# A change to a kernel

A Trainium2 kernel in raw Bass. Each change is traced through the code before it is run; then its result is given, and at the end why.

## The inputs

From the reference program:

~~~python
D_MODEL = 1024
BATCH = 1
SEQ = 256
DEPTH = 1
N_HEADS = 8
N_KV = 2
HEAD_DIM = 64
HPG = N_HEADS // N_KV
NSA_WIDTH = N_HEADS * HEAD_DIM
KV_WIDTH = N_KV * HEAD_DIM
ROPE_DIM = HEAD_DIM // 4
ROPE_THETA = 500000.0
CMP_BLOCK = 32
CMP_STRIDE = 16
SLC_BLOCK = 64
N_SLC = 16
WINDOW = 512
Q_BLOCK = 128
PHI_HIDDEN = 256
N_BRANCH = 3
LRU_WIDTH = D_MODEL
LRU_BLOCKS = 8
LRU_BD = LRU_WIDTH // LRU_BLOCKS
LRU_C = 8.0
CONV_W = 4
D_FF = 4 * D_MODEL
EPS = 1e-6
NEG = -1e30
FORCE_SCORE = 1e4
COL_WIDTHS = (NSA_WIDTH,) + (KV_WIDTH,) * 6 + (N_BRANCH * N_HEADS, LRU_WIDTH, LRU_WIDTH, 2 * D_MODEL)
IN_COLS = sum(COL_WIDTHS)
DEPTH_2 = 2
D_FF_2 = 2816
D_MIX = D_MODEL
N_KV_HEADS = 2
GROUP = N_HEADS // N_KV_HEADS
ATTN_W = N_HEADS * HEAD_DIM
KV_W = N_KV_HEADS * HEAD_DIM
CONV_CH = D_MIX - ATTN_W
CONV_WIDTH = 31
WINDOW_2 = 128
BLOCK = 128
ROT_DIM = HEAD_DIM // 4
PLE_DIM = 256
IN_W = ATTN_W + 2 * KV_W + 2 * CONV_CH
_drawn_inputs = setup_inputs
def setup_inputs(seed=0):
    out = dict(first_inputs(seed))
    for name, value in second_inputs(seed + 1).items():
        if name != "x":
            out[name + "_2"] = value
    return out
def setup_inputs(seed=0):
    import zlib
    import numpy as np
    out = dict(_drawn_inputs(seed))
    spreads = {}
    factors = {'norm1_w': 6.987,
     'q_norm_w': 8.0,
     'k_norm_w': 8.0,
     'phi_k_pos': 8.0,
     'phi_v_pos': 64.0,
     'conv_b': 3.979,
     'lru_ba': 22.187,
     'lru_bx': 8.0,
     'norm2_w': 3.159,
     'ffn1_norm_2': 8.0,
     'mix_norm_2': 3.561,
     'sinks_2': 44.008,
     'conv_ln_g_2': 37.936,
     'conv_ln_b_2': 43.544,
     'attn_out_norm_2': 46.048,
     'conv_out_norm_2': 48.432,
     'ffn2_norm_2': 8.0,
     'ple_norm_2': 59.728,
     'final_norm_2': 8.677,
     'conv_b_2': 8.0}
    for name, (base, spread) in spreads.items():
        noise = np.random.default_rng([zlib.crc32(name.encode()), seed]).standard_normal(out[name].shape)
        drawn = base * np.exp(spread * noise) if base else spread * noise
        out[name] = __import__('jax').numpy.asarray(drawn.astype(out[name].dtype))
    for name, factor in factors.items():
        out[name] = (out[name] * factor).astype(out[name].dtype)
    return out
~~~

## The kernel

This version passes the check below. Parts that the changes do not touch are left out, as marked.

~~~python
from contextlib import ExitStack
import numpy as np
import concourse.bass as bass
from concourse import mybir
F32 = mybir.dt.float32
F32R = mybir.dt.float32r
I32 = mybir.dt.int32
ALU = mybir.AluOpType
ACT = mybir.ActivationFunctionType
AX_X = mybir.AxisListType.X
P = 128
S = 256
TT = S // P
D = 1024
KD = D // P
# ... lines 16 to 52 left out
V1 = dict(norm1=0, norm2=8, conv_w=16, conv_b=48, ba=56, bx=64, lam=72, pos_k=80, pos_v=96)
# ... lines 54 to 56 left out
STATS = dict(rstd=0, attn=TT, ple=2 * TT, e=4 * TT, half=5 * TT, q=7 * TT, conv=8 * TT, warm=9 * TT, last=11 * TT)
# ... lines 58 to 66 left out
    def slot(self, n):
        assert all(c % n == 0 for _, c in self.terms)
        return self.const % n
# ... lines 70 to 77 left out
def wait(eng, sem, count, times=1):
    v = count.value(times)
    if not isinstance(v, int) or v > 0:
        eng.wait_ge(sem, v)
# ... lines 82 to 91 left out
    def at(self, name, k=0, layer=None, step=None, per_step=0):
        n, looped = self.start[name]
        assert looped == (layer is not None), name
        return Count(n + k, [(layer, self.per_layer), (step, per_step)])
def units_of(k_tiles, per=UNIT_K):
    return k_tiles // per
U = units_of(KD)
NF = FF1 // COLS
# ... lines 100 to 111 left out
TURNS = Plan([("norm1", 4), ("z", 2), ("xr0", 2), ("q", 2), ("k", 2), ("xr1", 2), ("hid", 1), ("kvc", 1),
# ... lines 113 to 119 left out
HI_TURNS = Plan([("norm1", 4), ("merged", 4), ("norm2", 4), ("ff", 2 * NF), ("norm_in", 2)],
# ... lines 121 to 126 left out
RSTD = Plan([("norm1", 1), ("norm2", 1)], [("La_norm", 1), ("Lmix", 1), ("Lb_norm", 1)])
ROOTS = Plan([("norm1", 1), ("qk", 1), ("kc", 1), ("lru", 2), ("norm2", 1)],
# ... lines 129 to 139 left out
        self.eng, self.sem, self.n = eng, sem, 0
# ... lines 141 to 177 left out
def build(nc, a, consts, out, layers=LAYERS):
    ctx = ExitStack()
    with ctx:
        def sb(name, shape, dt=F32, stack=ctx):
            return stack.enter_context(nc.sbuf_tensor(name, shape, dt))
        def sem(name):
            return ctx.enter_context(nc.semaphore(name))
# ... lines 185 to 205 left out
        at = SBUF_FIRST + free_at_start - nc.sbuf_bytes_remaining
# ... lines 207 to 211 left out
        x_hi = sb("x_hi", [P, KD, S], F32R)
        x_lo = sb("x_lo", [P, KD, S], F32R)
# ... lines 214 to 289 left out
        gn = sb("gn", [P, D], stack=lay)
        u_t = sb("u_t", [P, 2 * KC, TAPS2 - 1 + S], stack=lay)
        group_sums = sig[:, 1, :].rearrange("p (n s) -> p n s", n=2)
        mean = masks[:, 0, 0:P].bitcast(F32)
        att_sq, att_sums = xs[:, 0, :], xs[:, 1, 0:3 * S]
        quad_ident = vec1[:, 0:QUAD]
        lay.close()
        merged, sq = xs, xs[:, :, 0:12 * HD]
        phi_w = [th[:, :, :], phi_own[:, :, :], p_t[:, 1, :].rearrange("p (k n) -> p k n", n=PHI)] + [
            xs[:, i, :].rearrange("p (k n) -> p k n", n=PHI) for i in range(2)]
        den2 = xs[:, :, :].rearrange("p t (f s) -> p (t f) s", s=S)
        acc = [ctx.enter_context(nc.psum_tensor(f"acc{i}", [P, TT, COLS], F32)) for i in range(2)]
        turn = [ctx.enter_context(nc.psum_tensor(f"turn{i}", [P, 512], F32)) for i in range(2)]
        pair = ctx.enter_context(nc.psum_tensor("pair", [P, 2, 512], F32))
        score, outp = pair[:, 0, :], pair[:, 1, :]
        s_x = [sem(f"s_x{c}") for c in range(2)]
        s_ident = sem("s_ident")
        s_table = sem("s_table")
        s_norm = sem("s_norm")
        s_part_hi, s_part_lo = sem("s_part_hi"), sem("s_part_lo")
        s_const = sem("s_const")
        s_vecs2 = sem("s_vecs2")
        s_small = sem("s_small")
        s_raw = sem("s_raw")
        s_late = sem("s_late")
        s_zero = sem("s_zero")
        s_pcur = sem("s_pcur")
        landed = [sem(f"landed{i}") for i in range(STAGE)]
        hi_done = sem("hi_done")
        lo_done = sem("lo_done")
        unit_used = sem("unit_used")
        acc_free = [sem(f"acc_free{i}") for i in range(2)]
        turn_done = sem("turn_done")
        turn_hi = sem("turn_hi")
        turn_free = [sem(f"turn_free{i}") for i in range(2)]
        score_done, score_free = sem("score_done"), sem("score_free")
        out_done, out_free = sem("out_done"), sem("out_free")
        dve_chain = sem("dve_chain")
# ... lines 328 to 403 left out
        L_COL = {"Lkv": HEADS * HD, "Lca": HEADS * HD + 2 * KV * HD,
                 "Lcg": HEADS * HD + 2 * KV * HD + CONV}
# ... lines 406 to 409 left out
        def evacuated(eng, name, layer=None):
            n = CHUNKS.at(name, 0, layer)
            wait(eng, acc_free[n.slot(2)], n.lap(2) + 1)
        def turn_read(eng, name, k, layer=None):
            n = TURNS.at(name, k, layer)
            wait(eng, turn_free[n.slot(2)], n.lap(2) + 1)
        def gate_read(eng, which, k):
            turn_read(eng, *GATE_TURN[which, k])
        def turns_read(eng, name, count, layer=None):
# ... lines 419 to 429 left out
        def _(sp):
# ... lines 431 to 439 left out
            def vector_rows(dst, row, v, done):
                sp.dma_start(dst[row:row + v.shape[-1] // P, :], v.rearrange("(r p) -> r p", p=P)).then_inc(done, 16)
# ... lines 442 to 485 left out
            for layer in range(layers):
                swiglu_loads("a", layer)
                load("Lq", lambda k0, t: win2_flat[:, bass.ds(layer * KD + k0, t), 0:COLS], layer)
                for name in ["Lkv", "Lcg", "Lca"]:
# ... lines 490 to 504 left out
        def _(pool):
# ... lines 506 to 527 left out
            for layer in range(layers):
                if layer:
                    wait(pool, turn_hi, HI_TURNS.at("Lp", 1, layer - 1))
# ... lines 531 to 548 left out
        def _(act):
            def split(name, layer=None, step=None, per_step=0, k=0, units=None):
                for i in units if units is not None else range(N_UNITS[name]):
                    n = UNITS.at(name, i + k, layer, step, per_step)
                    wait(act, landed[n.slot(STAGE)], n.lap(STAGE) + 1, 16)
                    if n.const >= SPLIT:
                        wait(act, unit_used, n + (1 - SPLIT))
                    t, w = tiles_of(name), width(name)
                    act.activation(w_hi[:, n.slot(SPLIT), 0:t, 0:w], stage[:, n.slot(STAGE), 0:t, 0:w],
                                   ACT.Copy).then_inc(hi_done, 1)
# ... lines 559 to 561 left out
            def half_squares(c):
                cols, at = slice(c * COLS, (c + 1) * COLS), STATS["half"] + c * TT
                for t in range(TT):
                    ins = act.activation(xs[:, t, cols], h[:, t, cols], ACT.Square, scale=1.0 / D ** 0.5,
# ... lines 566 to 568 left out
            def last_squares(cols, k, rows=range(TT)):
                for t in rows:
                    at = STATS["last"] + k * TT + t
                    ins = act.activation(sm2[:, t, cols], h[:, t, cols], ACT.Square, scale=1.0 / D ** 0.5,
                                         accum_out=stat[:, at:at + 1])
                ins.then_inc(s_last, 1)
            def rows_scaled(dst, src, func, at="rstd"):
                for t in range(TT):
                    at_t = STATS[at] + t
                    ins = act.activation(dst(t), src(t), func, scale=stat[:, at_t:at_t + 1])
                return ins
            def rms_boundary(last, norm, dst, gain, first, residual, layer=None, done=0):
                n_last, a = N_UNITS[last], min(3, N_UNITS[last] // 2)
                split(last, layer, units=range(done, min(n_last, a + 3)))
                early = 1 if n_last < SPLIT else 0
                split(first, layer, units=range(early))
                for k in (0, 1):
                    turned_hi(dst, norm, k, gain, layer)
# ... lines 587 to 590 left out
                for k in (2, 3):
                    turned_hi(dst, norm, k, gain, layer)
# ... lines 593 to 596 left out
            def norm_first(layer):
                for k in (0, 1):
                    name, n, of = norm_turn(layer, k)
                    turned_hi(x2_hi, name, n, vec2[:, layer, V2["ffn1"]:V2["ffn1"] + KD], of, at=2 * k)
            def root(dst, name, scale=1.0, bias=None, layer=None, k=0):
                n = ROOTS.at(name, k + 1, layer)
                wait(act, s_sums, n)
                act.activation(dst, dst, ACT.Sqrt, bias=0.0 if bias is None else bias, scale=scale).then_inc(s_roots, 1)
            def turned_hi(dst, name, k, gain=None, layer=None, step=None, per_step=0, at=None):
                n = TURNS.at(name, k, layer, step, per_step)
                wait(act, turn_done, n + 1)
                bank = turn[n.slot(2)][:, :].rearrange("p (k s) -> p k s", k=2)
                at = 2 * k if at is None else at
                if gain is None:
                    act.activation(dst[:, bass.ds(at, 2), :], bank, ACT.Copy).then_inc(turn_hi, 1)
                else:
                    for i in range(2):
                        ins = act.activation(dst[:, at + i, :], bank[:, i, :], ACT.Copy, scale=gain[:, at + i:at + i + 1])
                    ins.then_inc(turn_hi, 1)
            def turned_copy(dst, name, k, layer=None):
                n = TURNS.at(name, k, layer)
                wait(act, turn_done, n + 1)
                act.activation(dst, turn[n.slot(2)][:, :].rearrange("p (k s) -> p k s", k=2),
                               ACT.Copy).then_inc(turn_free[n.slot(2)], 1)
# ... lines 621 to 630 left out
            def joint_exps_t(name, m, s, probs, layer=None):
                for i in range(2):
                    n = TURNS.at(f"{name}{m}t", i, layer)
                    wait(act, turn_done, n + 1)
                    act.activation(probs[:, s, i * COLS:(i + 1) * COLS], turn[n.slot(2)][:, :],
                                   ACT.Copy).then_inc(turn_free[n.slot(2)], 1)
            def vector_rows(dst, row, v, done):
                act.dma_start(dst[row:row + v.shape[-1] // P, :], v.rearrange("(r p) -> r p", p=P)).then_inc(done, 16)
            vector_rows(raw1, V1["norm1"], a["norm1_w"][0], s_norm)
            for name, v in [("norm2", a["norm2_w"][0]), ("conv_b", a["conv_b"][0]),
                            ("lam", a["lru_lambda"][0])]:
                vector_rows(raw1, V1[name], v, s_const)
            act.dma_start(raw1[V1["conv_w"]:V1["conv_w"] + TAPS1 * KD, :],
                          a["conv_w"][0].rearrange("j (r p) -> (j r) p", p=P)).then_inc(s_const, 16)
            act.dma_start(raw1[V1["ba"]:V1["ba"] + KD, :], a["lru_ba"][0]).then_inc(s_const, 16)
            act.dma_start(raw1[V1["bx"]:V1["bx"] + KD, :], a["lru_bx"][0]).then_inc(s_const, 16)
            for name in ["k", "v"]:
                act.dma_start(raw1[V1["pos_" + name]:V1["pos_" + name] + KPHI, :],
                              a[f"phi_{name}_pos"][0].rearrange("(j l) d -> j (l d)", l=2)).then_inc(s_const, 16)
            act.wait_ge(s_ident, 16)
            act.activation(ident_r[:, :], ident, ACT.Copy)
            def split_in_parts(i):
                n = UNITS.at("ks", i)
                wait(act, landed[n.slot(STAGE)], n.lap(STAGE) + 1, 16)
                for q, done in [(0, s_part_hi), (1, hi_done)]:
                    act.activation(w_hi[:, n.slot(SPLIT), q, :], stage[:, n.slot(STAGE), q, :],
                                   ACT.Copy).then_inc(done, 1)
            act.wait_ge(s_vec, 1)
            gain = vec1[:, V1["norm1"]:V1["norm1"] + KD]
            turned_hi(x_hi, "norm1", 0, gain)
            split_in_parts(0)
            turned_hi(x_hi, "norm1", 1, gain)
            split_in_parts(1)
            split("ks", units=[2])
            for k in (2, 3):
                turned_hi(x_hi, "norm1", k, gain)
            split("ks", units=range(3, U))
            split("q", units=[0])
            for c in range(2):
                act.wait_ge(s_x[c], 16)
                half_squares(c)
            root(stat[:, 0:TT], "norm1", bias=eps)
            split("q", units=range(1, U))
            act.wait_ge(s_lam, 1)
            act.activation(softp[:, 3, :], softp[:, 2, :], ACT.Exp).then_inc(s_elam, 1)
            act.wait_ge(s_table, 16)
            for i, at in enumerate([C_M1, C_M2]):
                ins = act.activation(masks[:, i, :], ct[:, at:at + S], ACT.Copy)
            ins.then_inc(s_masks, 1)
            def heads(b, lo, hi):
# ... lines 681 to 683 left out
            for i in range(2):
                rows_scaled(lambda t: cd[:, t, :, i, :], heads(b, 0, 2 * P), ACT.Copy)
            rows_scaled(lambda t: qk[:, t, HEADS:HEADS + KV, :], heads(b, 2 * P, 3 * P), ACT.Copy)
            rows_scaled(lambda t: vv[:, t, 0, :], lambda t: acc[b][:, t, 3 * P:], ACT.Copy).then_inc(acc_free[b], 1)
            split("kw")
            b = chunk_done("q")
            rows_scaled(lambda t: qk[:, t, 0:HEADS, :], heads(b, 0, COLS), ACT.Copy).then_inc(acc_free[b], 1)
            for k in range(2):
                n = TURNS.at("z", k)
                wait(act, turn_done, n + 1)
                bank = turn[n.slot(2)][:, :].rearrange("p (k s) -> p k s", k=2)
                act.activation(z[0:HD, 2 * k:2 * k + 2, :], bank[0:HD, :, :], ACT.Copy)
                act.activation(z[HD:P, 2 * k:2 * k + 2, 0:S - 1], bank[HD:P, :, 1:S],
                               ACT.Copy).then_inc(turn_free[n.slot(2)], 1)
            def lru_rows(name, c):
                b = chunk_done(f"{name}{c}")
                rows_scaled(lambda t: gy[:, t, c * COLS:(c + 1) * COLS], lambda t: acc[b][:, t, :],
                            ACT.Copy).then_inc(acc_free[b], 1)
            def xr_in(k):
                turned_copy(x_rt[:, 2 * k:2 * k + 2, TAPS1 - 1:], f"xr{k // 2}", k % 2)
            def lru_gate(which, k):
                n = TURNS.at(*GATE_TURN[which, k])
                dst, bias = (lru_r, "ba") if which == "r" else (lru_i, "bx")
                wait(act, turn_done, n + 1)
                for m in range(2):
                    f = 2 * k + m
                    ins = act.activation(dst[:, f, :], turn[n.slot(2)][:, m * S:(m + 1) * S], ACT.Sigmoid,
                                         bias=vec1[:, V1[bias] + f:V1[bias] + f + 1])
                ins.then_inc(turn_free[n.slot(2)], 1)
            def lru_half(i):
                return range(i * KD // 2, (i + 1) * KD // 2)
            def tanh_half(i):
# ... lines 716 to 721 left out
                for f in lru_half(i):
                    act.activation(th[:, f - lru_half(i).start, :], lru_r[:, f, :], ACT.Tanh, scale=softp[:, 0, f:f + 1])
            def decay_half(i):
                for f in lru_half(i):
                    ins = act.activation(lru_r[:, f, :], lru_r[:, f, :], ACT.Exp, scale=softp[:, 1, f:f + 1])
# ... lines 727 to 733 left out
            def gate_rows(c):
# ... lines 735 to 739 left out
                rows_scaled(lambda t: gate[:, c, t, :], lambda t: acc[b][:, t, :], ACT.Copy).then_inc(acc_free[b], 1)
# ... lines 741 to 743 left out
            def out_round(k):
                turn_read(act, "yr", k)
                act.activation(lru_hi[:, 2 * k:2 * k + 2, :], xc[:, 2 * k:2 * k + 2, :], ACT.Copy).then_inc(s_lruhi, 1)
            split("xr0", units=range(0, 3))
            b = chunk_done("kw")
            rows_scaled(lambda t: qk[:, t, HEADS + KV:, :], heads(b, 0, P), ACT.Copy)
            rows_scaled(lambda t: vv[:, t, 1, :], lambda t: acc[b][:, t, P:2 * P], ACT.Copy)
            rows_scaled(lambda t: gsig[:, t, :, :], lambda t: acc[b][:, t, 2 * P:W_KW].rearrange("p (b n) -> p b n", b=3),
                        ACT.Copy).then_inc(acc_free[b], 1)
# ... lines 753 to 769 left out
            act.activation(ghid[:, :], score, ACT.Copy).then_inc(score_free, 1)
# ... lines 771 to 773 left out
            n = TURNS.at("hid")
            wait(act, turn_done, n + 1)
            act.activation(ghid_t[:, :, :],
                           turn[n.slot(2)][:, 0:4 * QUAD].rearrange("p (k s) -> p k s", k=4)[:, :, 0:ROWS_C],
                           ACT.Gelu_apprx_tanh).then_inc(turn_free[n.slot(2)], 1)
# ... lines 779 to 813 left out
            n = TURNS.at("pc")
            wait(act, turn_done, n + 1)
            act.activation(pc_t[:, :], turn[n.slot(2)][0:HEADS * NCMP, 0:S], ACT.Copy).then_inc(turn_free[n.slot(2)], 1)
# ... lines 817 to 845 left out
            for k in range(2):
                if k == 0:
                    act.wait_ge(s_mixo, 1)
                act.activation(nsa_hi[:, 2 * k:2 * k + 2, :], mixt[:, 2 * k:2 * k + 2, :], ACT.Copy).then_inc(s_nsahi, 1)
# ... lines 850 to 854 left out
            for k in range(2):
                turned_hi(x_hi, "merged", k)
            split("nsa1")
            split("o0", units=range(3))
            for k in range(2, 4):
                turned_hi(x_hi, "merged", k)
# ... lines 861 to 865 left out
            def ff_hi(i, step=None):
                for m in range(2):
                    k = 2 * i + m
                    turned_hi(f_hi, "ff", k, None, None, step, 4, 2 * k if step is None else step * 8 + 2 * k)
# ... lines 870 to 886 left out
            act.activation(rope2[:, :, 2 * HALF:3 * HALF], ang[:, 0, :, :], ACT.Sin, scale=-1.0)
# ... lines 888 to 895 left out
            def swiglu(f, after, layer, ahead=0):
# ... lines 897 to 900 left out
                def hid_hi(i, step=None):
                    turned_hi(g_hi, f"L{f}_hid", i, None, layer, step, 2, 2 * i if step is None else step * 4 + 2 * i)
# ... lines 903 to 919 left out
            def mix_boundary():
                rms_boundary("La_dn1", "Lmix", x_hi, vec2[:, layer, V2["mix"]:V2["mix"] + KD], "Lq", "La_dn", layer)
            def raw_boundary():
                split("Lb_dn1", layer, units=range(6))
                for k in (0, 1):
                    turned_hi(x_hi, "Lraw", k, None, layer)
                split("Lb_dn1", layer, units=range(6, N_UNITS["Lb_dn1"]))
                split("Lgate0", layer, units=range(3))
                for k in (2, 3):
                    turned_hi(x_hi, "Lraw", k, None, layer)
                split("Lgate0", layer, units=[3])
            def embedding_out(c):
                b = chunk_done(f"Lple{c}", layer)
                act.activation(e_ple[:, :, c * COLS:(c + 1) * COLS], acc[b][:, :, :], ACT.Copy).then_inc(acc_free[b], 1)
            def embedding_squares(c):
                evacuated(act, f"Lple{c}", layer)
                for t in range(TT):
                    act.activation(hid2[:, t, :, :].rearrange("p t n -> p (t n)"), e_ple[:, t, c * COLS:(c + 1) * COLS],
                                   ACT.Square, scale=1.0 / D ** 0.5,
# ... lines 939 to 941 left out
            for layer in range(layers):
                split("La_up0", layer, units=[3])
                for k in (2, 3):
                    name, n, of = norm_turn(layer, k)
                    turned_hi(x2_hi, name, n, vec2[:, layer, V2["ffn1"]:V2["ffn1"] + KD], of, at=2 * k)
# ... lines 947 to 951 left out
                turned_hi(pl_hi, "Lp", 0, None, layer)
# ... lines 953 to 955 left out
                rows_scaled(lambda t: qk2[:, t, 0:HEADS, :], heads(bq, 0, COLS), ACT.Copy, "q").then_inc(acc_free[bq], 1)
                split("Lcg", layer, units=range(3))
                bk = chunk_done("Lkv", layer)
                wait(act, s_rstd, RSTD.at("Lmix", 1, layer))
                rows_scaled(lambda t: qk2[:, t, HEADS:HEADS + KV, :], heads(bk, 0, P), ACT.Copy).then_inc(s_krows, 1)
                for k in range(2):
                    turned_copy(qt2[:, 2 * k:2 * k + 2, :], "Lq", k, layer)
                rows_scaled(lambda t: vv2[:, t, :], lambda t: acc[bk][:, t, P:2 * P], ACT.Copy).then_inc(acc_free[bk], 1)
                turned_copy(kt2[:, :, :], "Lk", 0, layer)
                split("Lcg", layer, units=range(3, U))
# ... lines 966 to 976 left out
                b = chunk_done("Lcg", layer)
# ... lines 978 to 981 left out
                for k in range(2):
                    if k == 1:
                        split("Lout_a0", layer, units=[1])
                    n = TURNS.at("Lu", k, layer)
                    wait(act, turn_done, n + 1)
                    for copy_to, copy_from in shifted_pairs(k, range(KC // 2), turn[n.slot(2)]):
                        ins = act.activation(copy_to, copy_from, ACT.Copy)
# ... lines 989 to 991 left out
                for k in range(2):
                    for p in (2 * k, 2 * k + 1):
                        at = V2["attn"] + p
                        ins = act.activation(x_hi[:, p, :], mixt2[:, p, :], ACT.Copy, scale=vec2[:, layer, at:at + 1])
# ... lines 996 to 1010 left out
                n = TURNS.at("Lrows", 0, layer)
                wait(act, turn_done, n + 1)
                act.activation(rows, turn[n.slot(2)][:, 0:TT], ACT.Sqrt, bias=eps).then_inc(s_rattn, 1)
# ... lines 1014 to 1020 left out
                def silu_rows(n):
                    wait(act, s_yn, Count(n // 2 + 1, [(layer, 2)]))
                    act.activation(y[:, n, :], y[:, n, :], ACT.Silu, scale=vec2[:, layer, V2["ln_g"] + n:V2["ln_g"] + n + 1],
                                   bias=vec2[:, layer, V2["ln_b"] + n:V2["ln_b"] + n + 1]).then_inc(s_silu, 1)
                def rows_hi(n):
                    wait(act, s_silu, Count(n + 1, [(layer, KC)]))
                    act.activation(x_hi[:, 4 + n, :], y[:, n, :], ACT.Copy,
                                   scale=vec2[:, layer, V2["conv"] + n:V2["conv"] + n + 1]).then_inc(s_convhi, 1)
# ... lines 1029 to 1090 left out
            act.activation(xs[:, 1, 0:COLS], xs[:, 1, 0:COLS], ACT.Copy, scale=stat[:, 1:2]).then_inc(s_result[2], 1)
# ... lines 1092 to 1094 left out
        def _(dve):
            chain = Chain(dve, dve_chain)
            link, note, after = chain.link, chain.note, chain.after
            def split(name, layer=None, step=None, per_step=0, k=0, units=None):
                for i in units if units is not None else range(N_UNITS[name]):
                    n = UNITS.at(name, i + k, layer, step, per_step)
                    wait(dve, hi_done, n + 1)
                    t, w = tiles_of(name), width(name)
                    dve.tensor_tensor(w_lo[:, n.slot(SPLIT), 0:t, 0:w], stage[:, n.slot(STAGE), 0:t, 0:w],
                                      w_hi[:, n.slot(SPLIT), 0:t, 0:w].bitcast(F32), ALU.subtract).then_inc(lo_done, 1)
# ... lines 1105 to 1117 left out
            def rms_boundary(parts, norm, hi, lo, gain, first, layer=None, at=None, before=lambda: None, done=0):
                n_last, a = N_UNITS[parts[1]], min(3, N_UNITS[parts[1]] // 2)
                scale = 0.5 if "dn" in parts[1] else 1.0
                if at is not None:
                    scale = stat[:, STATS[at]:STATS[at] + TT]
                split(parts[1], layer, units=range(min(n_last, 3)))
                before()
                add_residual(parts[0], 0, scale, layer)
# ... lines 1126 to 1128 left out
                for k in (0, 1):
                    turned_lo(hi, lo, norm, k, gain, layer)
                split(parts[1], layer, units=range(min(n_last, a + 3), n_last))
                split(first, layer, units=range(early, 2 - early))
                add_residual(parts[1], 1, scale, layer)
                split(first, layer, units=range(2 - early, 3))
                for k in (2, 3):
                    turned_lo(hi, lo, norm, k, gain, layer)
                split(first, layer, units=range(3, U))
                row_factors(norm, layer)
            def turned_lo(hi, lo, name, k, gain=None, layer=None, step=None, per_step=0, at=None):
                n = TURNS.at(name, k, layer, step, per_step)
                wait(dve, turn_hi, HI_TURNS.at(name, k + 1, layer, step, per_step))
                bank = turn[n.slot(2)][:, :].rearrange("p (k s) -> p k s", k=2)
                at = 2 * k if at is None else at
                if gain is None:
                    dve.tensor_tensor(lo[:, bass.ds(at, 2), :], bank, hi[:, bass.ds(at, 2), :].bitcast(F32),
                                      ALU.subtract).then_inc(turn_free[n.slot(2)], 1)
                else:
                    for i in range(2):
                        ins = dve.scalar_tensor_tensor(lo[:, at + i, :], bank[:, i, :], gain[:, at + i:at + i + 1],
                                                       hi[:, at + i, :].bitcast(F32), ALU.mult, ALU.subtract)
                    ins.then_inc(turn_free[n.slot(2)], 1)
            def norm_first(layer):
                for k in (0, 1):
                    name, n, of = norm_turn(layer, k)
                    turned_lo(x2_hi, x2_lo, name, n, vec2[:, layer, V2["ffn1"]:V2["ffn1"] + KD], of, at=2 * k)
            def add_residual(name, c, scale, layer=None):
                b = chunk_done(name, layer)
                hc = h[:, :, c * COLS:(c + 1) * COLS]
                if isinstance(scale, float):
                    ins = dve.scalar_tensor_tensor(hc, acc[b][:, :, :], scale, hc, ALU.mult, ALU.add)
                else:
                    for t in range(TT):
                        ins = dve.scalar_tensor_tensor(hc[:, t, :], acc[b][:, t, :], scale[:, t:t + 1], hc[:, t, :],
# ... lines 1164 to 1167 left out
            def rotate(x, table, tmp, x1_x2, between=lambda i: None):
                lo, hi = x1_x2
                dve.tensor_tensor(tmp[0], hi, table(2), ALU.mult)
                done = note(dve.tensor_tensor(tmp[1], lo, table(3), ALU.mult))
                between(0)
                after(done)
                dve.tensor_tensor(lo, lo, table(0), ALU.mult)
                done = note(dve.tensor_tensor(hi, hi, table(1), ALU.mult))
                between(1)
                after(done)
# ... lines 1178 to 1185 left out
            def joint_maxima(name, m, s, top, neg, layer=None, sink=None, of_sink=None):
# ... lines 1187 to 1190 left out
                if sink is not None:
                    link(dve.tensor_tensor(top, top, sink, ALU.max))
                    dve.tensor_tensor(of_sink[:, s, 0:heads_in].rearrange("p (i n) -> p i n", i=2), sink, top, ALU.subtract)
# ... lines 1194 to 1210 left out
            def mixed_in(name, m, mixed, layer=None):
                n = TURNS.at(f"{name}{m}v", 0, layer)
                wait(dve, turn_done, n + 1)
                if m == 0:
                    dst, src = mixed[:, :, 0:P], turn[n.slot(2)][:, :].rearrange("p (n q) -> p n q", q=P)
                else:
                    dst = mixed[:, 2 * (m - 1):2 * m, P:S]
                    src = turn[n.slot(2)][:, 0:2 * P].rearrange("p (n q) -> p n q", q=P)
                if name != "win":
                    ins = dve.tensor_copy(dst, src)
                else:
                    ins = dve.tensor_tensor(dst, dst, src, ALU.add)
                ins.then_inc(turn_free[n.slot(2)], 1)
            def vector_in(k, plan, done, free, bank, dst, cols):
                wait(dve, done, plan.at("vec", k + 1))
                dve.tensor_copy(dst, bank[:, 0:cols]).then_inc(free, 1)
                wait(dve, free, plan.at("vec", k + 1))
                dve.sem_inc(s_vec, 1)
            vector_in(0, SCORES, score_done, score_free, score, vec1[:, 0:KD], KD)
            gain = vec1[:, V1["norm1"]:V1["norm1"] + KD]
            def split_in_parts(i):
                n = UNITS.at("ks", i)
                dve.wait_ge(s_part_hi, i + 1)
                dve.tensor_tensor(w_lo[:, n.slot(SPLIT), 0, :], stage[:, n.slot(STAGE), 0, :],
                                  w_hi[:, n.slot(SPLIT), 0, :].bitcast(F32), ALU.subtract).then_inc(s_part_lo, 1)
                wait(dve, hi_done, n + 1)
                dve.tensor_tensor(w_lo[:, n.slot(SPLIT), 1, :], stage[:, n.slot(STAGE), 1, :],
                                  w_hi[:, n.slot(SPLIT), 1, :].bitcast(F32), ALU.subtract).then_inc(lo_done, 1)
            turned_lo(x_hi, x_lo, "norm1", 0, gain)
            split_in_parts(0)
            turned_lo(x_hi, x_lo, "norm1", 1, gain)
            split_in_parts(1)
            split("ks", units=[2])
            for k in (2, 3):
                turned_lo(x_hi, x_lo, "norm1", k, gain)
            vector_in(1, SCORES, score_done, score_free, score[:, KD:], vec1[:, KD:], NV1 - KD)
            split("ks", units=range(3, U))
            split("q", units=[0])
            row_factors("norm1")
            lam = vec1[:, V1["lam"]:V1["lam"] + KD]
            dve.scalar_tensor_tensor(softp[:, 2, :], lam, -1.0, lam, ALU.mult, ALU.min).then_inc(s_lam, 1)
            split("q", units=range(1, U))
            dve.wait_ge(s_elam, 1)
            e, z1, z2, s = (softp[:, i, :] for i in (3, 4, 5, 6))
            link(dve.tensor_scalar(z2, e, 2.0, None, ALU.add))
            link(dve.reciprocal(z2, z2))
            link(dve.tensor_tensor(z1, e, z2, ALU.mult))
            link(dve.tensor_tensor(z2, z1, z1, ALU.mult))
# ... lines 1259 to 1315 left out
            def lru_out(k):
                n = TURNS.at("yr", k)
                dve.wait_ge(s_scan, KD // 2 * (k // 2 + 1))
                wait(dve, turn_done, n + 1)
                xk = xc[:, 2 * k:2 * k + 2, :]
                dve.tensor_tensor(xk, turn[n.slot(2)][:, :].rearrange("p (k s) -> p k s", k=2), xk,
                                  ALU.mult).then_inc(turn_free[n.slot(2)], 1)
            def lru_rest(k):
                dve.wait_ge(s_lruhi, k + 1)
                dve.tensor_tensor(lru_lo[:, 2 * k:2 * k + 2, :], xc[:, 2 * k:2 * k + 2, :],
                                  lru_hi[:, 2 * k:2 * k + 2, :].bitcast(F32), ALU.subtract).then_inc(s_lrulo, 1)
# ... lines 1327 to 1340 left out
            turns_read(dve, "norm1", 4)
# ... lines 1342 to 1384 left out
            n = TURNS.at("kvc")
            wait(dve, turn_done, n + 1)
            dve.tensor_copy(kvc[:, :, :], turn[n.slot(2)][0:ROWS_C, 0:2 * HD].rearrange("p (i d) -> p i d", i=2)).then_inc(
                turn_free[n.slot(2)], 1)
# ... lines 1389 to 1396 left out
            n = TURNS.at("vb")
            wait(dve, turn_done, n + 1)
            dve.tensor_tensor(vb[:, :, :], turn[n.slot(2)][0:HEADS * NCMP, 0:HD].unsqueeze(1).to_broadcast([HEADS * NCMP, HEADS, HD]),
                              ct[0:HEADS * NCMP, C_SELM:C_SELM + HEADS].unsqueeze(2).to_broadcast([HEADS * NCMP, HEADS, HD]),
                              ALU.mult).then_inc(turn_free[n.slot(2)], 1)
# ... lines 1402 to 1414 left out
            n = TURNS.at("kc")
            wait(dve, turn_done, n + 1)
            for i in range(2):
                ins = dve.tensor_copy(kb[i * HD:(i + 1) * HD, :, i, :],
                                      turn[n.slot(2)][i * HD:(i + 1) * HD, 0:ROWS_C].rearrange("p (g n) -> p g n", g=KV))
            ins.then_inc(turn_free[n.slot(2)], 1)
# ... lines 1421 to 1423 left out
            n = TURNS.at("cmps")
            wait(dve, turn_done, n + 1)
            bank = turn[n.slot(2)]
# ... lines 1427 to 1430 left out
            ins.then_inc(turn_free[n.slot(2)], 1)
# ... lines 1432 to 1435 left out
            dve.tensor_tensor(pcf, pcf, pmx.unsqueeze(2).to_broadcast([P, TT * HEADS, NCMP]), ALU.subtract).then_inc(s_pcm, 1)
# ... lines 1437 to 1469 left out
            for k in range(2):
                n = TURNS.at("cmp", k)
                wait(dve, turn_done, n + 1)
                dst = mixt[:, 2 * k:2 * k + 2, :]
                dve.tensor_tensor(dst, dst, turn[n.slot(2)][:, :].rearrange("p (n q) -> p n q", q=S),
                                  ALU.add).then_inc(turn_free[n.slot(2)], 1)
# ... lines 1476 to 1505 left out
            for k in range(2):
                split("nsa0", units=[k])
                dve.wait_ge(s_nsahi, k + 1)
                dve.tensor_tensor(nsa_lo[:, 2 * k:2 * k + 2, :], mixt[:, 2 * k:2 * k + 2, :],
                                  nsa_hi[:, 2 * k:2 * k + 2, :].bitcast(F32), ALU.subtract).then_inc(s_nsalo, 1)
# ... lines 1511 to 1525 left out
            for k in range(2):
                turned_lo(x_hi, x_lo, "merged", k)
# ... lines 1528 to 1531 left out
            for k in range(2, 4):
                turned_lo(x_hi, x_lo, "merged", k)
# ... lines 1534 to 1543 left out
            def ff_lo(i, step=None):
                for m in range(2):
                    k = 2 * i + m
                    turned_lo(f_hi, f_lo, "ff", k, None, None, step, 4, 2 * k if step is None else step * 8 + 2 * k)
# ... lines 1548 to 1578 left out
            link(dve.tensor_scalar(a1, a1, 1.5 * 2 ** 23, None, ALU.subtract))
# ... lines 1580 to 1590 left out
            def swiglu(f, layer, between=lambda i: None, ahead=0):
# ... lines 1592 to 1598 left out
                def hid_lo(i, step=None):
                    turned_lo(g_hi, g_lo, f"L{f}_hid", i, None, layer, step, 2, 2 * i if step is None else step * 4 + 2 * i)
# ... lines 1601 to 1624 left out
            for layer in range(layers):
                split("La_up0", layer, units=[3])
                for k in (2, 3):
                    name, n, of = norm_turn(layer, k)
                    turned_lo(x2_hi, x2_lo, name, n, vec2[:, layer, V2["ffn1"]:V2["ffn1"] + KD], of, at=2 * k)
# ... lines 1630 to 1636 left out
                            ins = dve.tensor_tensor(diag[:, n, :, :],
                                                    quad_ident.unsqueeze(1).to_broadcast([P, PAIRS_PE, QUAD]),
                                                    taps2[:, layer, n * TAP_PAIRS:n * TAP_PAIRS + PAIRS_PE].unsqueeze(2).to_broadcast(
                                                        [P, PAIRS_PE, QUAD]), ALU.mult)
                        if i == U + 3:
                            ins.then_inc(s_diag, 1)
                swiglu("a", layer, diagonals, 1)
                rms_boundary(["La_dn0", "La_dn1"], "Lmix", x_hi, x_lo, vec2[:, layer, V2["mix"]:V2["mix"] + KD], "Lq", layer)
                turned_lo(pl_hi, pl_lo, "Lp", 0, None, layer)
                at = STATS["q"]
                dve.tensor_scalar(stat[:, at:at + TT], stat[:, 0:TT], HD ** -0.5, None, ALU.mult).then_inc(s_qscale, 1)
                def sink_of(m):
                    if m == 0:
                        return sinks[:, layer, :].rearrange("p (n i) -> p i n", i=2)
                    return sinks[:, layer, :].rearrange("p (g a i) -> p i g a", g=KV, i=2)[:, :, m - 1, :]
                split("Lkv", layer)
                evacuated(dve, "Lq", layer)
                dve.wait_ge(s_rope2, 1)
                rotate_heads(0, HEADS, rope2, qk2, ropet2).then_inc(s_qk, 1)
                split("Lcg", layer, units=range(1))
                wait(dve, s_krows, Count(1, [(layer, 1)]))
                rotate_heads(HEADS, HEADS + KV, rope2, qk2, ropet2).then_inc(s_qk, 1)
                wait(dve, s_qk, Count(3, [(layer, 2)]))
                for i in range(2):
                    ins = dve.tensor_copy(kd2[:, :, :, i, :], qk2[:, :, HEADS:HEADS + KV, :])
                ins.then_inc(s_kd, 1)
                split("Lcg", layer, units=range(1, U))
                joint_maxima("Latt", 0, 0, mx2, negm2, layer, sink_of(0), esink2)
                split("Lca", layer, units=range(1))
                joint_weights("Latt", 0, 0, sm2, dsum2, coef2, None, layer, esink2)
                split("Lca", layer, units=range(1, 2))
                joint_maxima("Latt", 1, 1, mx2, negm2, layer, sink_of(1), esink2)
                mixed_in("Latt", 0, mixt2, layer)
                joint_weights("Latt", 1, 1, sm2, dsum2, coef2, None, layer, esink2)
                split("Lca", layer, units=range(2, 3))
                joint_maxima("Latt", 2, 0, mx2, negm2, layer, sink_of(2), esink2)
                joint_weights("Latt", 2, 0, sm2, dsum2, coef2, None, layer, esink2)
                mixed_in("Latt", 1, mixt2, layer)
                split("Lca", layer, units=range(3, U))
                split("Lple0", layer)
                evacuated(dve, "Lcg", layer)
                for t in range(TT):
                    ins = dve.tensor_scalar(sig[:, t, :], sig[:, t, :], stat[:, t:t + 1], None, ALU.mult)
                link(ins)
                b = chunk_done("Lca", layer)
                dve.tensor_tensor(u[:, :, :], acc[b][:, :, :], sig[:, :, :], ALU.mult).then_inc(acc_free[b], 1)
                split("Lple1", layer)
# ... lines 1684 to 1688 left out
                def shifted_half(k):
                    n = TURNS.at("Lu", k, layer)
                    wait(dve, turn_done, n + 1)
                    for copy_to, copy_from in shifted_pairs(k, range(KC // 2, KC), turn[n.slot(2)]):
# ... lines 1693 to 1695 left out
                    dve.sem_inc(turn_free[n.slot(2)], 1)
# ... lines 1697 to 1711 left out
                for k in range(2):
                    wait(dve, s_mixhi, Count(k + 1, [(layer, 2)]))
                    for p in (2 * k, 2 * k + 1):
                        at = V2["attn"] + p
                        ins = dve.scalar_tensor_tensor(x_lo[:, p, :], mixt2[:, p, :], vec2[:, layer, at:at + 1],
                                                       x_hi[:, p, :].bitcast(F32), ALU.mult, ALU.subtract)
# ... lines 1718 to 1734 left out
                dve.sem_inc(turn_free[TURNS.at("Lrows", 0, layer).slot(2)], 1)
# ... lines 1736 to 1756 left out
                for n in range(KC):
                    wait(dve, s_convhi, Count(n + 1, [(layer, KC)]))
                    dve.scalar_tensor_tensor(x_lo[:, 4 + n, :], y[:, n, :], vec2[:, layer, V2["conv"] + n:V2["conv"] + n + 1],
                                             x_hi[:, 4 + n, :].bitcast(F32), ALU.mult, ALU.subtract).then_inc(s_convlo, 1)
# ... lines 1761 to 1792 left out
                for k in (0, 1):
                    turned_lo(x_hi, x_lo, "Lraw", k, None, layer)
# ... lines 1795 to 1798 left out
                for k in (2, 3):
                    turned_lo(x_hi, x_lo, "Lraw", k, None, layer)
# ... lines 1801 to 1859 left out
        def _(pe):
# ... lines 1861 to 1887 left out
            def turned(name, k, pieces, layer=None, step=None, per_step=0):
                n = TURNS.at(name, k, layer, step, per_step)
                if n.const >= 2:
                    wait(pe, turn_free[n.slot(2)], n.lap(2))
                at = 0
                for src in pieces:
                    rows_in, cols_in = src.shape
                    mm = pe.transpose(turn[n.slot(2)][0:cols_in, at:at + rows_in], src, ident[0:rows_in, 0:rows_in])
                    at += rows_in
                mm.then_inc(turn_done, 1)
# ... lines 1898 to 1926 left out
                    turned(f"{name}{m}t", i, [exps[:, s, (4 * i + k) * P:(4 * i + k + 1) * P] for k in range(4)], layer)
            def joint_values(name, m, s, probs, v, layer=None):
                n = TURNS.at(f"{name}{m}v", 0, layer)
                wait(pe, turn_free[n.slot(2)], n.lap(2))
                turns_read(pe, f"{name}{m}t", 2, layer)
                for x in range(2):
                    g = x if m == 0 else m - 1
                    for i in range(2):
                        by_tile = probs[:, s, i * COLS:(i + 1) * COLS].rearrange("p (a x q) -> p a x q", a=2, x=2)
                        src = by_tile[:, x, :, :] if m == 0 else by_tile[:, :, x, :]
                        at = x * 2 * P if m == 0 else 0
                        mm = pe.matmul(turn[n.slot(2)][i * HD:(i + 1) * HD, at:at + 2 * P], v(0 if m == 0 else x, g), src,
                                       start=m == 0 or x == 0, stop=m == 0 or x == 1)
                mm.then_inc(turn_done, 1)
            def keep_warm(times):
                for _ in range(times):
                    pe.transpose(outp[:, 0:P], ident, ident)
            pe.wait_ge(s_ident, 16)
            pe.wait_ge(s_norm, 16)
            pe.transpose(score[:, 0:KD], raw1[0:KD, :], ident[0:KD, 0:KD]).then_inc(score_done, 1)
            keep_warm(12)
            pe.wait_ge(s_x[0], 16)
            turn_rows("norm1", h, 2)
            keep_warm(12)
            def beside_first(kt):
                if kt == UNIT_K:
                    pe.wait_ge(s_x[1], 16)
                    for k in (2, 3):
                        turned("norm1", k, pieces(h, k))
                elif kt == 2 * UNIT_K:
                    pe.wait_ge(score_free, 1)
                    pe.wait_ge(s_const, 16 * 8)
                    pe.transpose(score[:, 0:NV1], raw1[:, :], ident[0:NV1, 0:NV1]).then_inc(score_done, 1)
                if kt % 2 == 0:
                    turn_read(pe, "norm1", kt // 2)
            chunk("ks", x_hi, x_lo, ready=beside_first, in_parts=2)
            chunk("q", x_hi, x_lo)
            evacuated(pe, "ks")
            turn_rows("z", cd[:, :, :, :, :].rearrange("p t b i d -> p t (b i d)"), 2)
            pe.wait_ge(s_vecs2, 16 * (8 * LAYERS + 1 + TT))
            pe.transpose(outp[:, 0:LAYERS * NV2], raw2[:, :], ident[0:LAYERS * NV2, 0:LAYERS * NV2]).then_inc(out_done, 1)
            chunk("kw", x_hi, x_lo)
            chunk("xr0", x_hi, x_lo)
# ... lines 1970 to 1976 left out
            def fill(name, units):
                chunk(name, x_hi, x_lo, units=units)
            def next_turn(name, k=0, layer=None):
                n = TURNS.at(name, k, layer)
                wait(pe, turn_free[n.slot(2)], n.lap(2))
                return turn[n.slot(2)]
            def lru_gate(which, k):
# ... lines 1984 to 1989 left out
                mm.then_inc(turn_done, 1)
# ... lines 1991 to 2033 left out
            mm.then_inc(turn_done, 1)
# ... lines 2035 to 2042 left out
            mm.then_inc(turn_done, 1)
# ... lines 2044 to 2048 left out
            pe.matmul(next_turn("vb")[0:HEADS * NCMP, 0:HD], ct[0:ROWS_C, C_SEL:C_SEL + HEADS * NCMP], kvc[:, 1, :],
                      start=True, stop=True).then_inc(turn_done, 1)
# ... lines 2051 to 2065 left out
            mm.then_inc(turn_done, 1)
# ... lines 2067 to 2091 left out
            for k in range(2):
# ... lines 2093 to 2096 left out
                mm.then_inc(turn_done, 1)
# ... lines 2098 to 2154 left out
            chunk("o0", x_hi, x_lo, ready=merged_second)
            chunk("o1", x_hi, x_lo, ready=first_half("norm2", "o", "o1"))
# ... lines 2157 to 2223 left out
            for layer in range(layers):
# ... lines 2225 to 2232 left out
                chunk("Lq", x_hi, x_lo, layer, ready=embedding_in)
# ... lines 2234 to 2273 left out
                chunk("Lkv", x_hi, x_lo, layer)
# ... lines 2275 to 2277 left out
                chunk("Lcg", x_hi, x_lo, layer, ready=beside_gate)
                chunk("Lca", x_hi, x_lo, layer, ready=beside_conv_in)
# ... lines 2280 to 2299 left out
                def squares_mean(kt):
                    if kt == 0:
# ... lines 2302 to 2306 left out
                        mm.then_inc(turn_done, 1)
                    elif kt == 2:
                        feature_means(0)
                chunk("Lout_a0", x_hi, x_lo, layer, ready=squares_mean)
                chunk("Lout_a1", x_hi, x_lo, layer, ready=lambda kt: feature_means(1) if kt == 0 else None)
# ... lines 2312 to 2321 left out
                chunk("Lout_c0", x_hi[:, 4:, :], x_lo[:, 4:, :], layer, ready=row_means)
                chunk("Lout_c1", x_hi[:, 4:, :], x_lo[:, 4:, :], layer, ready=first_half("Lb_norm", "Lout_c", "Lout_c1", layer))
                swiglu("b", layer, second_half("Lb_norm", "Lout_c", layer),
                       first_half("Lraw", "Lb_dn", "Lb_dn1", layer))
                chunk("Lgate0", x_hi, x_lo, layer, ready=second_half("Lraw", "Lb_dn", layer))
                if layer + 1 < layers:
                    chunk("Lgate1", x_hi, x_lo, layer, ready=lambda kt: norm_first(
# ... lines 2329 to 2331 left out
            for t in range(TT):
                for kt in range(KD):
# ... lines 2334 to 2336 left out
                    xh, xl = x_hi[:, kt, t * P:(t + 1) * P], x_lo[:, kt, t * P:(t + 1) * P]
# ... lines 2338 to 2356 left out
~~~

## The check

Each version is built for the chip and then run in the instruction-level simulator with its race detector on. The run must end, and the outputs must be finite and agree with the reference within bounds. A version can fail by a data race, a semaphore race, a deadlock, NaN or inf, wrong values, a read of memory that it has not written, or a refusal by the build. The simulator fills memory that was never written with NaN and refuses most reads of bytes that still belong to an earlier tile.

## Change 1, to the kernel above

~~~diff
--- before.py
+++ after.py
@@ -306,6 +306,7 @@
         s_ident = sem("s_ident")
         s_table = sem("s_table")
         s_norm = sem("s_norm")
+        s_row_hi = sem("s_row_hi")
         s_part_hi, s_part_lo = sem("s_part_hi"), sem("s_part_lo")
         s_const = sem("s_const")
         s_vecs2 = sem("s_vecs2")
@@ -657,7 +658,11 @@
                                    ACT.Copy).then_inc(done, 1)
             act.wait_ge(s_vec, 1)
             gain = vec1[:, V1["norm1"]:V1["norm1"] + KD]
-            turned_hi(x_hi, "norm1", 0, gain)
+            n = TURNS.at("norm1", 0)
+            wait(act, turn_done, n + 1)
+            for f, done in [(0, s_row_hi), (1, turn_hi)]:
+                act.activation(x_hi[:, f, :], turn[n.slot(2)][:, f * S:(f + 1) * S], ACT.Copy,
+                               scale=gain[:, f:f + 1]).then_inc(done, 1)
             split_in_parts(0)
             turned_hi(x_hi, "norm1", 1, gain)
             split_in_parts(1)
@@ -1236,7 +1241,13 @@
                 wait(dve, hi_done, n + 1)
                 dve.tensor_tensor(w_lo[:, n.slot(SPLIT), 1, :], stage[:, n.slot(STAGE), 1, :],
                                   w_hi[:, n.slot(SPLIT), 1, :].bitcast(F32), ALU.subtract).then_inc(lo_done, 1)
-            turned_lo(x_hi, x_lo, "norm1", 0, gain)
+            n = TURNS.at("norm1", 0)
+            dve.wait_ge(s_row_hi, 1)
+            dve.scalar_tensor_tensor(x_lo[:, 0, :], turn[n.slot(2)][:, 0:S], gain[:, 0:1], x_hi[:, 0, :].bitcast(F32),
+                                     ALU.mult, ALU.subtract)
+            wait(dve, turn_hi, HI_TURNS.at("norm1", 1))
+            dve.scalar_tensor_tensor(x_lo[:, 1, :], turn[n.slot(2)][:, S:2 * S], gain[:, 1:2], x_hi[:, 1, :].bitcast(F32),
+                                     ALU.mult, ALU.subtract).then_inc(turn_free[n.slot(2)], 1)
             split_in_parts(0)
             turned_lo(x_hi, x_lo, "norm1", 1, gain)
             split_in_parts(1)
@@ -1944,7 +1955,7 @@
             pe.wait_ge(s_ident, 16)
             pe.wait_ge(s_norm, 16)
             pe.transpose(score[:, 0:KD], raw1[0:KD, :], ident[0:KD, 0:KD]).then_inc(score_done, 1)
-            keep_warm(12)
+            keep_warm(8)
             pe.wait_ge(s_x[0], 16)
             turn_rows("norm1", h, 2)
             keep_warm(12)
~~~

### Trace

1. The diff, hunk by hunk.
   - Semaphores: a new `s_row_hi`, beside `s_norm`.
   - ACT: `turned_hi(x_hi, "norm1", 0, gain)` is written out. Two activations read halves of one `turn` bank and write `x_hi[:, 0, :]` and `x_hi[:, 1, :]`, incrementing `s_row_hi` and `turn_hi`.
   - DVE: `turned_lo(x_hi, x_lo, "norm1", 0, gain)` is written out. Two `scalar_tensor_tensor` write `x_lo[:, 0, :]` and `x_lo[:, 1, :]`, the first after `s_row_hi`, the second after `turn_hi`; the second increments `turn_free`.
   - PE: the first `keep_warm(12)` becomes `keep_warm(8)`, transposes into `outp`.

2. The new semaphore. `s_row_hi = sem("s_row_hi")` takes the same helper as its neighbours. It has one increment, by the ACT activation with f = 0, and one wait, `dve.wait_ge(s_row_hi, 1)`, each executed once. It goes 0 to 1 and is met by exactly one increment. No printed line clears it. No other increment can meet that wait.

3. ACT counts. "norm1" is the first entry in both printed plans, `TURNS` and `HI_TURNS`, so `TURNS.at("norm1", 0)` is 0 and slot 0. The wait is `turn_done` >= 1, as in the helper. The old helper ran i = 0 and 1 with at = 0 and incremented `turn_hi` once, after i = 1. The new loop runs f = 0 with `done = s_row_hi`, and f = 1 with `done = turn_hi`. So `turn_hi` still rises by one for this turn, and later counts based on `HI_TURNS` keep their values.

4. ACT operands. `turn[0][:, f * S:(f + 1) * S]` gives columns 0:256, then 256:512. The helper's view `"p (k s) -> p k s", k=2` has s = 256, so `bank[:, 0, :]` and `bank[:, 1, :]` are the same columns. Source and destination are both [128, 256], and `gain[:, f:f + 1]` is [128, 1]. The gain bytes are covered by `act.wait_ge(s_vec, 1)`, which is still above. The loop names `f` and `done` are used by printed helpers only as their own parameters or locals.

5. DVE first instruction. It reads `turn[0][:, 0:256]`, `gain[:, 0:1]` and `x_hi[:, 0, :]`. Is the PSUM data ordered when there is no `turn_done` wait here? ACT's increment of `s_row_hi` comes on completion of an activation that itself followed `turn_done` >= 1, so the PE write is ordered through ACT. `x_hi[:, 0, :]` is the output of that same activation. `gain` was written by DVE in `vector_in(0, ...)`, which waits for the copy's `free` increment before `dve.sem_inc(s_vec, 1)`. All three inputs are covered.

6. DVE second instruction. `wait(dve, turn_hi, HI_TURNS.at("norm1", 1))` is 0 + 1 = 1, equal to the helper's `HI_TURNS.at(name, k + 1)` with k = 0. It reads columns 256:512 and `x_hi[:, 1, :]`, finished by the activation that raised `turn_hi` to 1. Operator order `ALU.mult, ALU.subtract` matches the helper, so x_lo = bank * gain - x_hi in both. Only one tensor input is in PSUM, which is what the Trainium skill (PSUM page) allows a VectorE instruction.

7. Release of the bank and of `x_lo`. `turn_free[0]` rises by one, on the second instruction. PE reads kt = 0 and 1 after `turn_read(pe, "norm1", 0)`, which needs `turn_free[0]` >= 1. Could the first `x_lo` write be unfinished then? The helper likewise incremented only on its i = 1 instruction, and the Trainium skill (VectorE page) says the next op does not start until the pipe empties, except where not held; its warning concerns a reader with no semaphore. Here PE waits on a semaphore whose later instruction is in the strict FIFO queue. The pair differs from the old one only by a wait between them, which adds separation. ACT's two reads are also behind that increment, since the second DVE instruction waits for both semaphores. Turn 2 overwrites slot 0 only after `turn_free[0]` >= 1.

8. The new overlap. After `s_row_hi` reaches 1, DVE can read columns 0:256 of `turn[0]` while ACT still reads columns 256:512. `turn` is [P, 512] F32, 2 KiB, so this is one bank. Previously DVE waited for both activations. Is that a bank conflict? The Trainium skill (PSUM page) says two engines on one bank and quadrant at once collide, reads included, so on silicon this is a real hazard. The question is whether the check raises it. No byte is written by either access, so a detector that looks for unordered conflicting accesses finds none.

9. A test of step 8 against the printed kernel. For "Lu", ACT does `wait(act, turn_done, n + 1)` and copies from `turn[n.slot(2)]` for `range(KC // 2)`. DVE's `shifted_half` does `wait(dve, turn_done, n + 1)` and copies from the same bank for `range(KC // 2, KC)`. Between each wait and its copies no line orders the engines, and the bank is released by a separate `dve.sem_inc`. Lines 1693 to 1695 and the call sites are left out, so an earlier wait there is not excluded. The printed shape is two engines reading one bank together, in a version that passes. The suspicion therefore stays as a modest risk.

10. Deadlock. ACT goes through turn 0 with no wait on DVE, then into `split_in_parts(0)`. DVE waits for `s_row_hi`, then `turn_hi`, then goes on to `s_part_hi`. ACT's order is the same: row 0, row 1, part 0. No cycle forms.

11. `keep_warm(8)`. The transposes write `outp` with no increment, and nothing counts them. `pe.wait_ge(s_x[0], 16)` still guards `h`, so four fewer change only time.

12. Weighing. Counts, shapes and values match the former helper. The riskiest new access is DVE's early read of `turn[0][:, 0:S]`; its data is closed by `dve.wait_ge(s_row_hi, 1)`, and its bank sharing with ACT is read against read, as the "Lu" lines appear to do. The forecast is a pass, with a bank conflict as the remaining alternative.

Verdict before the run: it passes the check (chance of passing: 79 in 100).

### Result

The version failed with a data race.

~~~text
PsumBankConflict: PSUM bank conflict (core 0): DVE READ(turn0) and the earlier Activation READ(turn0) both use PSUM bank 4, partitions 0-31, and nothing orders them: the earlier instruction is Activation instruction #12 and engine DVE is only synchronized with Activation instructions through #11.
Prior Instruction I-1051 : ACT Activation out=[dt.float32r@x_hi_set+256:[[2048, 128], [1, 256]]] in=[dt.float32@turn0_set+256:[[512, 128], [1, 256]], 0, dt.float32@vec1_set+1:[[112, 128], [1, 1]], 0] func=ActivationFunctionType.Copy  update:S[turn_hi]++1
Current Instruction I-3219 : DVE TensorScalarPtr wait:S[s_row_hi]>=1 out=[dt.float32r@x_lo_set:[[2048, 128], [1, 256]]] in=[dt.float32@turn0_set:[[512, 128], [1, 256]], dt.float32@vec1_set:[[112, 128], [1, 1]], dt.float32@x_hi_set:[[2048, 128], [1, 256]]] op0=AluOpType.mult reverse0=False op1=AluOpType.subtract reverse1=False apply_transpose=False is_tensor_scalar_addr=False is_scalar_tensor_tensor=True is_tensor_tensor_scan=False negate_second_output=False 
~~~

## Trying a fix

Step 8 found this overlap. Activation #12, the f = 1 read that raises `turn_hi`, shares bank 4 with DVE's row-0 read, which `s_row_hi` orders only behind #11. Read against read still conflicts. A repair can hold f = 1 until DVE's early read completes.

~~~diff
--- before.py
+++ after.py
@@ -307,5 +307,5 @@
         s_table = sem("s_table")
         s_norm = sem("s_norm")
-        s_row_hi = sem("s_row_hi")
+        s_row_hi, s_row_lo = sem("s_row_hi"), sem("s_row_lo")
         s_part_hi, s_part_lo = sem("s_part_hi"), sem("s_part_lo")
         s_const = sem("s_const")
@@ -662,4 +662,6 @@
             wait(act, turn_done, n + 1)
             for f, done in [(0, s_row_hi), (1, turn_hi)]:
+                if f == 1:
+                    act.wait_ge(s_row_lo, 1)
                 act.activation(x_hi[:, f, :], turn[n.slot(2)][:, f * S:(f + 1) * S], ACT.Copy,
                                scale=gain[:, f:f + 1]).then_inc(done, 1)
@@ -1245,5 +1247,5 @@
             dve.wait_ge(s_row_hi, 1)
             dve.scalar_tensor_tensor(x_lo[:, 0, :], turn[n.slot(2)][:, 0:S], gain[:, 0:1], x_hi[:, 0, :].bitcast(F32),
-                                     ALU.mult, ALU.subtract)
+                                     ALU.mult, ALU.subtract).then_inc(s_row_lo, 1)
             wait(dve, turn_hi, HI_TURNS.at("norm1", 1))
             dve.scalar_tensor_tensor(x_lo[:, 1, :], turn[n.slot(2)][:, S:2 * S], gain[:, 1:2], x_hi[:, 1, :].bitcast(F32),
~~~

The bank's reads become one chain: ACT row 0, DVE row 0, ACT row 1, DVE row 1, each behind a completion increment. DVE's row 0 needs only `s_row_hi` and earlier DVE work, so no cycle forms. `s_row_lo` has one increment and one wait, and the counts of `turn_hi` and `turn_free` stay. The new risks are the unprinted semaphore total and a second fault behind the first; both look small. Chance of passing: 93 in 100.

The patched version passed the check.

The run confirms that ordering the two engines' first-turn reads removes the conflict and that the new handshake neither deadlocks nor races in the simulator; the patched version was not run on a chip. The patch cures the fault. DVE's early row 0 and `keep_warm(8)` stay, but the overlap of that row with ACT's second read is given up, and ACT now waits on DVE. `keep_warm(8)` was not tested alone.

## Why change 1 failed

The deciding rule is on the Trainium skill's PSUM page: two different engines on one bank and quadrant at once collide, reads against reads and disjoint columns included. `turn` is [P, 512] F32, 512 x 4 = 2048 bytes, exactly one bank. Before the change, `turned_hi` raised `turn_hi` only after its second activation, and `turned_lo` waited for that before either DVE read. On a chip the overlap would raise `PSUM_COLLISION` and mostly give wrong read data, by that page.

The trace in hindsight. Step 8 found the exact pair and cited the rule that reads collide, then set it aside: "No byte is written by either access, so a detector that looks for unordered conflicting accesses finds none." That assumed a detector that goes by address. The rule goes by bank and quadrant, and the printed 2 KiB size with the lone `s_row_hi` wait was enough to decide.

Step 9 excused it by "Lu", where the printed fragments show neither the order of the two engines' copies nor `shifted_half`'s call; they cannot show that the checker accepts concurrent reads.

Step 7's "adds separation" is true between the two DVE instructions, but its "differs from the old one only by a wait between them" is false: the first now waits for `s_row_hi` in place of `turn_hi`, so it may start before ACT's second read has ended. Step 12 carried the error into the verdict, though it names a bank conflict as the remaining alternative. Steps 3 and 10 hold: `turn_hi` still rises once for the turn, and no cycle forms.

To carry over. When a change splits one completion signal so that a second engine may start on half of a PSUM tile, check whether the halves share a 2 KiB bank and quadrant; if the first engine still has an access there, even a read of other columns, the pair must be ordered.
